# A change to a kernel

A Trainium2 kernel in Tile. Each change is traced through the code before it is run; then its result is given, and at the end why.

## The inputs

From the reference program:

~~~python
D_MODEL = 1024
BATCH = 1
SEQ = 512
DEPTH = 2
DEC_BATCH = 8
DEC_SEQ = 4
PAST_LEN = 4096
PAGE_SIZE = 128
N_META = 16
N_MIXERS = 2
N_GDN = (DEPTH + 1) // 2
N_RWKV = DEPTH // 2
GDN_HEADS = 8
GDN_DK = 128
GDN_DV = 128
GDN_QK = GDN_HEADS * GDN_DK
GDN_V = GDN_HEADS * GDN_DV
GDN_CONV = 4
GDN_CONV_DIM = 2 * GDN_QK + GDN_V
GDN_IN = GDN_CONV_DIM + GDN_V + 2 * GDN_HEADS
GDN_CHUNK = 64
RWKV_N = 64
RWKV_HEADS = D_MODEL // RWKV_N
DECAY_LORA = 64
AAA_LORA = 64
MV_LORA = 32
GATE_LORA = 160
D_FF = 2816
FFN_CONV = 3
RMS_EPS = 1e-6
L2_EPS = 1e-6
GN_EPS = 64e-5
kernel_name = 'hybrid_gdn_rwkv7_convffn_meta_step'
F32 = jnp.float32
_first_inputs = setup_inputs
_narrow_inputs = setup_inputs
~~~

The reference program's inputs, by name, type and shape:

~~~text
x_prompt: float32 [1, 512, 1024]
x_sample: float32 [8, 4, 1024]
state_gdn_S: float32 [1, 8, 8, 128, 128]
state_gdn_conv: float32 [1, 8, 3, 3072]
state_rwkv_S: float32 [1, 8, 16, 64, 64]
state_rwkv_shift: float32 [1, 8, 1024]
state_ffn_conv: float32 [2, 8, 2, 2816]
meta_tokens: float32 [16, 1024]
norm_mix: float32 [2, 1024]
norm_ffn: float32 [2, 1024]
norm_final: float32 [1024]
gdn_w_in: float32 [1, 1024, 4112]
gdn_conv_w: float32 [1, 4, 3072]
gdn_A_log: float32 [1, 8]
gdn_dt_bias: float32 [1, 8]
gdn_norm_w: float32 [1, 128]
gdn_w_out: float32 [1, 1024, 1024]
rwkv_mix: float32 [1, 6, 1024]
rwkv_wr: float32 [1, 1024, 1024]
rwkv_wk: float32 [1, 1024, 1024]
rwkv_wv: float32 [1, 1024, 1024]
rwkv_wo: float32 [1, 1024, 1024]
rwkv_w0: float32 [1, 1024]
rwkv_w1: float32 [1, 1024, 64]
rwkv_w2: float32 [1, 64, 1024]
rwkv_a0: float32 [1, 1024]
rwkv_a1: float32 [1, 1024, 64]
rwkv_a2: float32 [1, 64, 1024]
rwkv_g1: float32 [1, 1024, 160]
rwkv_g2: float32 [1, 160, 1024]
rwkv_k_k: float32 [1, 1024]
rwkv_k_a: float32 [1, 1024]
rwkv_r_k: float32 [1, 16, 64]
rwkv_ln_w: float32 [1, 1024]
rwkv_ln_b: float32 [1, 1024]
rwkv_v0: float32 [0, 1024]
rwkv_v1: float32 [0, 1024, 32]
rwkv_v2: float32 [0, 32, 1024]
ffn_w_up: float32 [2, 1024, 5632]
ffn_conv_w: float32 [2, 3, 2816]
ffn_w_down: float32 [2, 2816, 1024]
~~~

## The kernel

This version passes the check below. Parts that the changes do not touch are left out, as marked.

~~~python
import math
from contextlib import ExitStack
import numpy as np
import concourse.bass as bass
import concourse.tile as tile
from concourse import mybir
F32 = mybir.dt.float32
F32R = mybir.dt.float32r
I32 = mybir.dt.int32
AF = mybir.ActivationFunctionType
ALU = mybir.AluOpType
AX = mybir.AxisListType
PSUM = bass.MemoryType.PSUM
# ... lines 14 to 19 stand in the diff
KF = 22
NB = 8
class Env:
    invlag, invlag2, ls1, ls2 = 30.0, 40.0, 2.25, 2.0
    fair = 0
    d1, d2, d3, d4, a1 = 0.5, 0.5, 0.0, 0.0, 0
    def __init__(self, tc, stack, I, O):
        self.tc, self.nc, self.I, self.O = tc, tc.nc, I, O
        self.stack = stack
    def pool(self, name, bufs=1, space=None, stack=None):
        kw = {} if space is None else {"space": space}
        return (stack or self.stack).enter_context(self.tc.tile_pool(name=name, bufs=bufs, **kw))
def setup(E):
    nc = E.nc
    E.plan, E.ready = [], []
    E.const = E.pool("const")
    E.wp = E.pool("wp", WB)
    E.xp = E.pool("xp")
    E.pd = E.pool("pd", 2, PSUM)
    E.pv = E.const.tile([P, PV_N], F32, tag="pv", name="pv")
    nc.scalar.dma_start(out=E.pv, in_=E.I["pv"])
    E.cm = E.const.tile([P, CM_N], F32, tag="cm", name="cm")
    E.rest = E.const.tile([P, 48], F32, tag="rest", name="rest")
    nc.vector.tensor_scalar(E.rest, pvec(E, "mix", 0, 48), -1.0, 1.0, op0=ALU.mult, op1=ALU.add)
    E.ones = E.cm[:, CM["ones"]:CM["ones"] + P]
    E.ident = E.cm[:, CM["ident"]:CM["ident"] + P]
def pvec(E, name, j=0, n=1):
    return E.pv[:, PV[name] + j:PV[name] + j + n]
def load_piece(E, src, kt, M, lo_eng, R=P):
# ... lines 49 to 54 left out
    lo_eng.tensor_tensor(lo[:R, :kt, :M], raw[:R, :kt, :M], hi[:R, :kt, :M].bitcast(F32), op=ALU.subtract)
    return hi, lo
def load_stack(E, src, R, lo, tag):
# ... lines 58 to 62 left out
    nc.vector.tensor_tensor(hi[lo], raw[lo], hi[lo].bitcast(F32), op=ALU.subtract)
    return hi
def plan(E, src, kts, M=P, eng=None, R=P):
    k = 0
    for kt in kts:
        E.plan.append((src[:, k:k + kt, :], kt, M, eng or E.nc.vector, R))
        k += kt
def fetch(E):
    while len(E.ready) <= AHEAD and E.plan:
        a = E.plan.pop(0)
        E.ready.extend(a() if callable(a) else [load_piece(E, *a)])
def dense_g(E, kts, xs, split, M=P, hook=None, room=None):
    nc = E.nc
    ps = (room or E.pd).tile([P, 2, 512], F32, tag="pd", name="pd")
    halves = [(0, 0, split), (1, split, T)]
    K = sum(kts)
    k = 0
    for kt in kts:
        fetch(E)
        hi, lo = E.ready.pop(0)
        for kk in range(kt):
            xh, xl = xs[k]
            for w, x in ((hi, xh), (hi, xl), (lo, xh)):
                for b, c0, c1 in halves:
                    nc.tensor.matmul(ps[:M, b, :c1 - c0], lhsT=w[:, kk, :M], rhs=x[:, c0:c1],
                                     start=(k == 0 and w is hi and x is xh),
                                     stop=(k == K - 1 and w is lo))
            if hook is not None:
                hook(k)
            k += 1
            yield 0.715
    return ps
def dense_halves(E, kts, xs, split):
    nc = E.nc
    ps = E.pd.tile([P, 2, 512], F32, tag="pd", name="pd")
    w = []
    for kt in kts:
        fetch(E)
        hi, lo = E.ready.pop(0)
        w += [(hi[:, k, :], lo[:, k, :]) for k in range(kt)]
    for b, c0, c1 in ((0, 0, split), (1, split, T)):
        for k, ((hi, lo), (xh, xl)) in enumerate(zip(w, xs)):
            for i, (a, x) in enumerate(((hi, xh), (hi, xl), (lo, xh))):
                nc.tensor.matmul(ps[:, b, :c1 - c0], lhsT=a, rhs=x[:, c0:c1], start=(k == i == 0), stop=(k == len(xs) - 1 and i == 2))
    return ps
def dense(E, kts, xs, split, M=P, room=None):
    g = dense_g(E, kts, xs, split, M, None, room)
    while True:
        try:
            next(g)
        except StopIteration as e:
            return e.value
# ... lines 115 to 120 left out
    return E.xp.tile([P, KD, T], dtype, tag=f"big{ring}", name=name, bufs=2)
# ... lines 122 to 125 left out
def split_x(E, x, g, xh, xl):
    nc = E.nc
    if g is None:
        nc.scalar.activation(xh, x, AF.Copy)
        nc.vector.tensor_tensor(xl, x, xh.bitcast(F32), op=ALU.subtract)
    else:
        nc.scalar.activation(xh, x, AF.Copy, scale=g)
        nc.vector.scalar_tensor_tensor(xl, x, g, xh.bitcast(F32), op0=ALU.mult, op1=ALU.subtract)
class Norm:
    def __init__(self, E):
        self.E, self.n = E, 0
        self.acc = E.xp.tile([P, T], F32, tag="s", name="s", bufs=2)
    def add(self, x, tmp, spread=False):
        E, nc = self.E, self.E.nc
        if self.n == 0:
            sq = self.acc
        elif self.n < KD - 1:
            sq = tmp.tile([P, T], F32, tag="sq", name="sq")
        else:
            sq = self.last = E.xp.tile([P, T], F32, tag="s", name="sl", bufs=2)
        if spread and self.n % 2:
            nc.vector.tensor_tensor(sq, x, x, op=ALU.mult)
        else:
            nc.scalar.activation(sq, x, AF.Square)
        if 0 < self.n < KD - 1:
            nc.gpsimd.tensor_tensor(self.acc, self.acc, sq, op=ALU.add)
        self.n += 1
    def scale(self, bank):
        E, nc = self.E, self.E.nc
        ps = bank([8])
# ... lines 156 to 170 left out
def first_input(E):
    nc = E.nc
    with ExitStack() as st:
        tp = E.pool("x0", 2, stack=st)
        norm, pair = Norm(E), big_pair(E, "x", (0, 0))
        xs = [tp.tile([P, T], F32, tag="x", name="x", bufs=KD) for _ in range(KD)]
        for m in range(KD):
            nc.sync.dma_start(out=xs[m], in_=E.I["xT"][m])
            if m == 3:
                nc.sync.dma_start(out=E.cm, in_=E.I["cm"])
        for m in range(KD):
            split_x(E, xs[m], pvec(E, "norm_mix0", m), pair[0][:, m], pair[1][:, m])
            norm.add(xs[m], tp, True)
    return pair, norm
def plan_ffn(E, layer):
    for j in range(KF):
        plan(E, E.I["w_up"][layer, j], [KD])
        plan(E, E.I["w_up"][layer, KF + j], [KD])
    for m in range(KD):
        plan(E, E.I["w_down"][layer, m], [8, 8, 6])
def ffn(E, layer, xs, norm, ring, x_dram, sink):
    nc, I, O = E.nc, E.I, E.O
    with ExitStack() as st:
        ar = E.pool(f"ffn{layer}", 1, stack=st)
        tp = E.pool(f"ffnt{layer}", 2, stack=st)
        state = ar.tile([P, KF, 16], F32, tag="fst", name="fst")
        nc.sync.dma_start(out=state, in_=I["ffn_state"][layer])
# ... lines 198 to 201 left out
        for j in range(KF):
            ps = dense(E, [KD], xs, 296)
            if j == 0:
                s = norm.scale(bank)
# ... lines 206 to 216 left out
            wj = [pvec(E, f"ffn_conv{layer}", j * 3 + i) for i in range(3)]
# ... lines 218 to 225 left out
            ps = dense(E, [KD], xs, 280)
# ... lines 227 to 234 left out
            nc.vector.tensor_tensor(hl, h, hh.bitcast(F32), op=ALU.subtract)
            hs.append((hh, hl))
        nc.sync.dma_start(out=O["ffn_new"][layer], in_=news)
        for m in range(KD):
            xo = tp.tile([P, T], F32, tag="xo", name="xo")
            nc.sync.dma_start(out=xo, in_=x_dram[m])
            ps = dense(E, [8, 8, 6], hs, 280)
# ... lines 242 to 245 left out
def rsqrt(E, tp, out, x, shape, tag, rows=None):
# ... lines 247 to 249 left out
    if rows is not None:
# ... lines 251 to 258 left out
class Weave:
    def __init__(self, E, ls):
        self.tc, self.ls, self.fair = E.tc, ls, E.fair
        self.now, self.idle, self.slots, self.chains, self.banks = 0.0, 0.0, [], [], []
    def chain(self, g, delay=0.0, first=False, run=False, ahead=0):
        if run:
            delay += next(g)[1] * self.ls
        self.chains.insert(0 if first else len(self.chains), [g, self.now + delay, ahead])
    def step(self):
        self.banks = [t for t in self.banks if t > self.now]
        for c in sorted(self.chains, key=lambda c: c[1]) if self.fair else self.chains:
            if c[1] <= self.now and len(self.banks) <= 2:
# ... lines 271 to 280 left out
                if w is None:
# ... lines 282 to 287 left out
        while self.slots:
            gate, g = self.slots[0]
            if gate is not None:
                if not gate():
                    return False
                self.slots[0][0] = None
                if LOG:
                    print(f"{self.now:.0f} slot {g.__name__}")
# ... lines 296 to 298 left out
            except StopIteration:
                self.slots.pop(0)
        return False
    def run(self):
        while self.slots or self.chains:
# ... lines 304 to 308 left out
def tri_inverse(E, U, L, tmp, n, R, w=None):
    nc = E.nc
    nc.gpsimd.memset(L.rearrange("p a b -> p (a b)")[:n, 0:R * R:R + 1], -1.0)
    for i in range(R - 2, -1, -1):
        m = R - i
        c0 = i if w is None else 0
        k = m if w is None else w
        t = tmp[:n, :m * k].rearrange("p (a b) -> p a b", a=k)
# ... lines 317 to 319 left out
def plan_gdn(E):
    g = E.nc.gpsimd
    plan(E, E.I["w_ab"], [KD], 32)
    for m in (*range(8, 16), *range(8), *range(16, 32)):
        plan(E, E.I["w_in"][m], [KD], eng=None if m in (8, 9) else g)
    for m in range(KD):
        plan(E, E.I["gdn_out"][m], [KD])
def bank_of(pg):
    def bank(shape):
        t = pg.tile([P, 512], F32, tag="pg", name="pg")
# ... lines 330 to 337 left out
def gdn(E, xp, norm, x_dram, sink):
    nc, I, O = E.nc, E.I, E.O
    H = 8
    xs = tiles(xp)
    st = ExitStack()
    with st:
# ... lines 344 to 348 left out
        nc.sync.dma_start(out=gc, in_=I["gc"])
# ... lines 350 to 370 left out
        tp = E.pool("gdnt", 2, stack=stA)
        nc.gpsimd.memset(sq, 1.0)
        ps = dense(E, [KD], xs, 280, M=32)
        first = [dense(E, [KD], xs, 296)]
        s = norm.scale(bank_of(pq))
        first.append(dense(E, [KD], xs, 296, room=pe))
        ab = tp.tile([32, T], F32, tag="vT", name="ab")
        nc.vector.tensor_tensor(halves280(ab), ps[:32, :, :280], halves280(s[:32]), op=ALU.mult)
        W = Weave(E, E.ls1)
# ... lines 380 to 384 left out
        def gates():
# ... lines 386 to 393 left out
            nc.vector.tensor_tensor(g, abt[:, :, 0:8], pvec(E, "gdn_dt", 0, 8).unsqueeze(1).to_broadcast([P, 5, 8]), op=ALU.add)
            nc.scalar.activation(t1, g, AF.Abs)
            nc.scalar.activation(t1, t1, AF.Exp, scale=-1.0)
            nc.scalar.activation(beta, abt[:, :, 8:16], AF.Exp, scale=-1.0)
            ea = ar.tile([P, 8], F32, tag="ea", name="ea")
            nc.scalar.activation(ea, pvec(E, "gdn_A", 0, 8), AF.Exp)
            nc.vector.tensor_scalar(t2, t1, 1.0, None, op0=ALU.add)
            nc.scalar.activation(t3, t2, AF.Ln)
            nc.vector.scalar_tensor_tensor(t1, t2, -1.0, t1, op0=ALU.add, op1=ALU.subtract)
# ... lines 403 to 417 left out
            for i, e in ((0, eg), (1, esl)):
                nc.scalar.activation(e[:, 1:5, :], pq[:, i, 1:5, :], AF.Exp)
                nc.scalar.activation(e[:48, 0, :], pq[:48, i, 0, :], AF.Exp)
# ... lines 421 to 423 left out
            nc.scalar.activation(egl, pl, AF.Exp)
# ... lines 425 to 427 left out
            for h in range(H):
# ... lines 429 to 433 left out
                nc.scalar.activation(AQ[:, h, :, 1, :], pdm, AF.Exp)
# ... lines 435 to 443 left out
            nc.scalar.activation(AQ0[:, :, 1, :], pdm[:48], AF.Exp)
# ... lines 445 to 447 left out
        def conv_tile(m, out):
            conv_out(m, (yield from dense_g(E, [KD], xs, 296)), out)
        def conv_out(m, ps, out):
            stt = tp.tile([P, 8, 3], F32, tag="cst", name="cst")
            nc.sync.dma_start(out=stt, in_=I["gdn_state"][m])
# ... lines 453 to 465 left out
            cw = [pvec(E, "gdn_conv", m * 4 + i) for i in range(4)]
            ct = tp.tile([P, 584], F32, tag="ct", name="ct", bufs=1)
            nc.scalar.activation(cv, gp[:, 0:584], AF.Copy, scale=cw[0])
            nc.scalar.activation(ct, gp[:, 3:587], AF.Copy, scale=cw[3])
# ... lines 470 to 475 left out
        def slot_k(h):
            yield from conv_tile(8 + h, K[:, h, :])
            W.chain(ktokens(h), 5.0)
        def slot_q(h):
            yield from conv_tile(h, Q[:, h, :])
            W.chain(qtokens(h), 5.0)
# ... lines 482 to 492 left out
        def masked(X, h, i):
            while masks[0] <= h:
                yield None
            pa = bank([4, P])
            for c in range(4):
                o, n = col(1 + c)
                nc.tensor.matmul(pa[:, c, :], lhsT=K[:, h, o:o + n], rhs=X[:, h, o:o + n], start=True, stop=True)
            for c in range(4):
                a = AQ[:, h, c]
                nc.vector.scalar_tensor_tensor(a[:, i], pa[:, c], w[:, h, 1 + c:2 + c], a[:, 1], op0=ALU.mult, op1=ALU.mult)
            yield 0.9, 0.7, 1
            while masks[0] < 9:
                yield None
            pa = bank([48])
            nc.tensor.matmul(pa[:48], lhsT=K[:, h, 0:48], rhs=X[:, h, 0:48], start=True, stop=True)
            a = AQ0[:, h]
            nc.vector.scalar_tensor_tensor(a[:, i], pa[:48], w[:48, h, 0:1], a[:, 1], op0=ALU.mult, op1=ALU.mult)
            yield 0.1, 1.0, 1
        def ktokens(h):
            while not masks[0]:
# ... lines 513 to 539 left out
            if done[0] == 8:
# ... lines 541 to 543 left out
                W.chain(inverse(), 4.0)
        def qtokens(h):
            token_major(Q, h, 1)
            yield 0.5, 1.0, 2
            while done[0] <= h:
# ... lines 549 to 551 left out
        def inverse():
            Lt = ar.tile([P, 32, 32], F32, tag="zi", name="il", bufs=4)
            U = ar.tile([P, 32, 32], F32, tag="zi", name="iu", bufs=4)
            tmp = ar.tile([P, 1024], F32, tag="zi", name="it", bufs=4)
# ... lines 556 to 563 left out
            nc.sync.dma_start(out=U0, in_=I["ublk"])
            tri_inverse(E, U, Lt, tmp, P, 32)
            nc.sync.dma_start(out=UI.rearrange("j n i t -> (j n) i t"), in_=U)
            tri_inverse(E, U0, L0, tmp, 96, 16, 4)
# ... lines 568 to 577 left out
            for p in range(2):
                W.chain(merges(p))
        def merges(p):
# ... lines 581 to 595 left out
            for b0 in (0, 64):
# ... lines 597 to 600 left out
                nc.scalar.activation(Ap[r1, :, r2], pu[r1], AF.Copy, scale=-1.0)
                if b0 == 0:
# ... lines 603 to 605 left out
                    nc.scalar.activation(Tt[r2, :, 0:32], pt[r2], AF.Copy, scale=-1.0)
# ... lines 607 to 616 left out
            nc.scalar.activation(Ap[lo, :, up], pu[lo], AF.Copy, scale=-1.0)
            if p < 2:
                W.chain(merges(p + 2), 2.0)
            yield 0.95, 1.5, 1
        def slot_v(h):
            v = tp.tile([P, T], F32, tag="vT", name="vT")
            yield from conv_tile(16 + h, v)
            W.chain(vtokens(h, v), 5.0)
        def vtokens(h, v):
# ... lines 626 to 632 left out
            nc.scalar.activation(vtok0[:, h], p0[:48], AF.Copy, scale=nk[:48, h, 0:1])
            yield 0.5, 2.0, 2
        zs = []
        def slot_z(h):
            ps = yield from dense_g(E, [KD], xs, 280)
            if h % 2 == 0:
                zs.append(ar.tile([P, 2, T], F32, tag="zi", name="z", bufs=4))
# ... lines 640 to 642 left out
        for h in range(2):
            conv_out(8 + h, first[h], K[:, h, :])
        st0.close()
        bank = bank_of(E.pool("pg", 4, PSUM, stack=st))
        W.chain(gates(), 3.0)
        for h in range(2):
            W.chain(ktokens(h), 5.0)
        W.slots = [[None, f(h)] for f in (slot_k, slot_q, slot_v) for h in range(H)][2:]
        W.slots += [[None, slot_z(h)] for h in range(H)]
# ... lines 652 to 656 left out
        tp = E.pool("gdnr", 2, stack=stC)
# ... lines 658 to 669 left out
        nc.vector.tensor_tensor(ks0[r3], ktok0[r3], ks0[r3].bitcast(F32), op=ALU.subtract)
        ms = ar.tile([P, H, 5], F32, tag="ms", name="ms")
        nw = pvec(E, "gdn_norm", 0, 1)
# ... lines 673 to 677 left out
        def c0_load(h):
            S0s[h] = Xa[:, h % 4]
            nc.sync.dma_start(out=S0s[h], in_=I["gdn_S0"][h])
# ... lines 681 to 696 left out
        def c0_c(h):
# ... lines 698 to 704 left out
            nc.vector.tensor_tensor(ys[32:64], py[:32], ys[:32].bitcast(F32), op=ALU.subtract)
# ... lines 706 to 750 left out
        sg = samples()
        def finish(c, n, o, rows, tok):
# ... lines 753 to 756 left out
            eng = nc.vector if c == 4 else nc.gpsimd
            for hf in range(2):
                hs = slice(4 * hf, 4 * hf + 4)
                eng.tensor_tensor(tok[:, hs], tok[:, hs], rs[:rows, hs].unsqueeze(2).to_broadcast([rows, 4, P]), op=ALU.mult)
            for hf in range(2):
# ... lines 762 to 765 left out
                for p in range(2):
                    h = 4 * hf + 2 * p
                    nc.vector.scalar_tensor_tensor(K[:, h:h + 2, o:o + n], pt[:, 2 * p:2 * p + 2], nw,
# ... lines 769 to 774 left out
        for c in range(4):
# ... lines 776 to 780 left out
            for p in range(4):
# ... lines 782 to 791 left out
                next(sg, 0)
            for p in range(4):
# ... lines 794 to 798 left out
                next(sg, 0)
            for p in range(4):
# ... lines 801 to 812 left out
                next(sg, 0)
            if c:
                finish(c, P, col(c)[0], P, vtok[:, c - 1])
        for _ in sg:
# ... lines 817 to 826 left out
        tp = E.pool("gdno", 2, stack=st)
        ot = tiles(os_)
        for m in range(KD):
            xo = tp.tile([P, T], F32, tag="xo", name="xo")
            nc.sync.dma_start(out=xo, in_=x_dram[m])
            ps = dense_halves(E, [KD], ot, 280)
            nc.vector.tensor_tensor(halves280(xo), ps[:, :, :280], halves280(xo), op=ALU.add)
            sink(m, xo, tp)
KAP = math.exp(-0.5)
def plan_rwkv(E):
    g, I = E.nc.gpsimd, E.I
    for a in FIRST:
# ... lines 839 to 847 stand in the diff
    E.plan.append(lambda: [load_stack(E, I["w_g2b"], 96, slice(64, 96), "hi")])
    for i in range(2):
        for m in range(KD):
            plan(E, I["w_o"][m][:, 4 * i:4 * i + 4, :], [4])
def col64(c):
    return (0, 48) if c == 0 else (48 + 64 * (c - 1), 64)
def tri_inplace(E, X, tmp, n, R):
    nc = E.nc
    nc.gpsimd.memset(X.rearrange("p a b -> p (a b)")[:n, 0:R * R:R + 1], 1.0)
    N = tmp.shape[1]
    for i in range(R - 2, -1, -1):
        m = R - 1 - i
        step = min(m, N // m)
        for c1 in range(R, i + 1, -step):
            c0 = max(c1 - step, i + 1)
            m1, k = c1 - i - 1, c1 - c0
            t = tmp[:n, :m1 * k].rearrange("p (a b) -> p a b", a=k)
            nc.vector.tensor_tensor(t.rearrange("p n j -> p j n"), X[:n, i + 1:c1, c0:c1],
                                    X[:n, i, i + 1:c1].unsqueeze(2).to_broadcast([n, m1, k]), op=ALU.mult)
# ... lines 867 to 870 left out
def first_lora(E, name, parts):
    nc = E.nc
    M = parts[-1][1]
    raw, hi, lo = [E.wp.tile([P, KD, P], t, tag=g, name=g)[:, :, :M] for g, t in (("raw", F32), ("hi", F32R), ("lo", F32R))]
    nc.scalar.dma_start(out=raw, in_=E.I[name])
    for a, b, j, i in parts:
        mix = (E.rest if i == 0 else pvec(E, "mix", 0, 48))[:, 8 * j:8 * j + 8]
        nc.gpsimd.tensor_tensor(raw[:, :, a:b], raw[:, :, a:b], mix.unsqueeze(2).to_broadcast([P, KD, b - a]), op=ALU.mult)
    nc.scalar.activation(hi, raw, AF.Copy)
    nc.vector.tensor_tensor(lo, raw, hi.bitcast(F32), op=ALU.subtract)
    if name == "w_g1b":
        E.g1b = raw[:, :, 32:]
    return hi, lo
def rwkv(E, xp, norm, x_dram, sink):
    nc, I, O = E.nc, E.I, E.O
    st = ExitStack()
    with st:
        ar = E.pool("rw", 1, stack=st)
        dp = E.pool("rwd", 1, DRAM, stack=st)
        pg = E.pool("pr", 4, PSUM, stack=st)
        bank = bank_of(pg)
        KR = ar.tile([P, KD, 9, 2, 64], F32, tag="KR", name="KR")
        KB = ar.tile([P, KD, 9, 2, 64], F32, tag="KB", name="KB")
        for t in (KR, KB):
            for i in range(2):
                nc.gpsimd.memset(t[:, :, 0, i, 48:64], 0.0)
        el = ar.tile([P, KD, 17], F32, tag="el", name="el")
        ssq = ar.tile([P, 9, 16], F32, tag="ssq", name="ssq")
        nw = ar.tile([P, 9, 16], F32, tag="nw", name="nw")
        rc = ar.tile([P, RC_N], F32, tag="rc", name="rc")
        nc.sync.dma_start(out=rc, in_=I["rc"])
# ... lines 902 to 910 left out
        UI = dp.tile([2, 2, 8, 8, 32, 32], F32, tag="UI", name="UI")
        LI0 = dp.tile([2, 3, 8, 16, 16], F32, tag="LI0", name="LI0")
        UI0 = dp.tile([2, 3, 8, 16, 16], F32, tag="UI0", name="UI0")
        x2 = dp.tile([KD, P, T], F32, tag="x2", name="x2")
        W = Weave(E, E.ls2)
        B = {}
        up, dn = slice(64, 128), slice(0, 64)
        stT = ExitStack()
        tp = E.pool("rwt", 2, stack=stT)
        reset = tp.tile([P, 576], F32, tag="reset", name="reset", bufs=1)
        nc.sync.dma_start(out=reset, in_=I["reset"])
# ... lines 922 to 931 stand in the diff
        s = norm.scale(bank)
        def scaled(tag, ps, r=slice(0, P), bufs=2):
            n = r.stop - r.start
            t = tp.tile([P, 576], F32, tag=tag, name="lora", bufs=bufs)[:n, :T]
            nc.vector.tensor_tensor(halves280(t), ps[r, :, :280], halves280(s[:n]), op=ALU.mult)
            return t
        la, lg = scaled("sq", pa), scaled("th", pg, bufs=1)
        ps = dense(E, [KD], xs, 280, M=64)
        pz = bank([8])[:32]
        for k in range(KD):
            nc.tensor.matmul(pz, lhsT=E.g1b[:, k, :], rhs=shift[:, k, 0:8], start=(k == 0), stop=(k == KD - 1))
        lc, t = scaled("sg", ps, slice(0, 32), 1), scaled("sq", ps, slice(32, 64))
        nc.vector.tensor_copy(t[:, 3:28:4], pz[:, 1:8])
        nc.vector.tensor_tensor(lc[:, 0:1], lc[:, 0:1], pz[:, 0:1], op=ALU.add)
        nc.gpsimd.memset(t[:, 31:32], 0.0)
        nc.vector.tensor_tensor(lc[:, 1:], lc[:, 1:], t[:, :T - 1], op=ALU.add)
        def to_gate(t, i):
            n = t.shape[0]
            nc.scalar.activation(t, t, AF.Sigmoid)
            nc.sync.dma_start(out=gd[:n, i], in_=t)
        to_gate(lc, 1)
# ... lines 953 to 959 stand in the diff
            nc.vector.tensor_tensor(t[:, 0:1], t[:, 0:1], ps[:, 1, 279:280], op=ALU.add)
            nc.vector.tensor_tensor(t[:, 1:], t[:, 1:], l[:, :T - 1], op=ALU.add)
        before(la, pa, "sq", 2)
        th = [tp.tile([P, 576], F32R, tag=g, name=g, bufs=1)[:, :T] for g in ("tha", "dc")]
        tl = tp.tile([P, T], F32R, tag="thl", name="thl", bufs=1)
        for i, r in enumerate((dn, up)):
            nc.scalar.activation(th[i][r], la[r], AF.Copy if i == 0 else AF.Tanh)
            if i:
                nc.scalar.activation(la[r], la[r], AF.Tanh)
            nc.vector.tensor_tensor(tl[r], la[r], th[i][r].bitcast(F32), op=ALU.subtract)
            nc.scalar.activation(th[i][(up, dn)[i]], la[r], AF.Copy)
        XX, H = big(E, F32, "XX", 0), big(E, F32, "H", 1)
        for m in range(KD):
            nc.sync.dma_start(out=H[:, m], in_=x_dram[m])
            nc.vector.scalar_tensor_tensor(H[:, m], H[:, m], pvec(E, "norm_mix1", m), s, op0=ALU.mult, op1=ALU.mult)
            eng = nc.gpsimd if m % 2 else nc.vector
            eng.tensor_tensor(XX[:, m, 1:], H[:, m, :T - 1], H[:, m, 1:], op=ALU.subtract)
            nc.vector.tensor_tensor(XX[:, m, 0:33:4], shift[:, m], H[:, m, 0:33:4], op=ALU.subtract)
        nc.gpsimd.tensor_copy(shn[:, :, 0:8], H[:, :, 3:32:4])
        nc.gpsimd.tensor_copy(shn[:, :, 8], H[:, :, T - 1])
        nc.sync.dma_start(out=O["rwkv_sh"], in_=shn)
        def produce(j, k):
            t = tp.tile([P, T], F32, tag="mixed", name="mixed")
            nc.vector.scalar_tensor_tensor(t, XX[:, k], pvec(E, "mix", 8 * j + k), H[:, k], op0=ALU.mult, op1=ALU.add)
            nc.scalar.activation(xh[:, k], t, AF.Copy)
            eng = nc.gpsimd if k % 2 else nc.vector
            eng.tensor_tensor(xl[:, k], t, xh[:, k].bitcast(F32), op=ALU.subtract)
        while True:
            try:
                next(pg)
            except StopIteration as e:
                pg = e.value
                break
        before(lg, pg, "sq", 2)
        to_gate(lg, 0)
        def making(j):
            return lambda k: produce(j, k)
        def slot(evac, M=P, hook=None, split=280):
            ps = yield from dense_g(E, [KD], xs, split, M, hook)
            evac(ps[:, :, :280] if split == 280 else ps)
        def pieces(ps, t):
            f = ps.rearrange("p a b -> p (a b)")[:, 48:976].rearrange("p (a b) -> p a b", b=464)[:, :, :256]
            return ((ps[:, 0, :48], t[:, 0, :48]),
                    (f.rearrange("p a (b c) -> p a b c", c=64), t[:, 1:9].rearrange("p (a b) c -> p a b c", a=2)))
# ... lines 1004 to 1020 stand in the diff
                        nc.tensor.matmul(bs[b], lhsT=w[r, m, :], rhs=x[r, c0:c1], start=(x is not tl), stop=(x is tl))
                then(m, bs)
                yield 0.47, E.d4, 2
        def sigmoids(t, bs, bias):
            for a, b in ((bs[0][:, :48], t[:, 0, :48]), (bs[0][:, 48:], t[:, 1:5, :]), (bs[1], t[:, 5:9, :])):
# ... lines 1026 to 1071 stand in the diff
                        else:
                            nc.vector.scalar_tensor_tensor(b, a, sc, b, op0=ALU.mult, op1=ALU.mult)
                W.chain(sums(m, sq), 2.0)
            return f
        def sums(m, sq):
            pt = bank([9, 2])
            for c in range(9):
                o, n = col64(c)
                nc.tensor.matmul(pt[64:128, c, :], lhsT=sq[:, o:o + 64], rhs=blk2, start=True, stop=True)
            nc.vector.tensor_copy(ssq[64:128, :, 2 * m:2 * m + 2], pt[64:128])
            if m % 4 == 3:
                hs = slice(2 * m - 6, 2 * m + 2)
                q = ssq[64:128, :, hs]
                nc.vector.tensor_scalar(q, q, 1e-6, None, op0=ALU.add)
# ... lines 1086 to 1093 stand in the diff
        def chunks4(x):
            return x[:, :4096].rearrange("p (c h i t) -> p c h i t", c=4, h=8, i=2)
        def after_keys():
            stT.close()
            ap = E.pool("rwa", 1, stack=stA)
            xx = XX.rearrange("p k t -> p (k t)")
            B["lo"] = [chunks4(xx), None]
            A58 = ap.tile([P, 4096], F32, tag="A58", name="A")
            B["hi"] = [chunks4(A58), None]
            B["scr"] = [xx, A58]
            a0 = ap.tile([P, 2, 8, 48], F32, tag="A0", name="A0")
            A0[0] = (a0[:, 0], a0[:, 1])
            B["TY"] = ap.tile([P, 16, 32], F32, tag="TY", name="TY")
            B["prod"] = ap.tile([P, T], F32, tag="prod", name="prod")
            B["ks"] = ap.tile([P, 512], F32, tag="ks", name="ks")
            W.chain(rec(0), ahead=E.a1)
            W.chain(all_products(0))
            W.chain(ktokens(0))
            yield 0, 0, 0
# ... lines 1113 to 1122 left out
        def products(G, c):
            o, n = col64(c)
            pa = [bank([4, 2, 64]) for hh in range(2)]
            for u in range(4):
                for hh in range(2):
                    r = slice(64 * hh, 64 * hh + 64)
                    nc.tensor.matmul(pa[hh][:, u], lhsT=KB[r, 4 * G + u, c], rhs=KR[r, 4 * G + u, c], start=True, stop=True)
            for hh in range(2):
                if c == 0:
                    for i in range(2):
                        nc.vector.tensor_tensor(A0[G][i][:, hh::2], pa[hh][:, :, i, :n],
                                                mask0[:, i].unsqueeze(1).to_broadcast([P, 4, n]), op=ALU.mult)
                else:
                    nc.vector.tensor_tensor(A[G][c][:, hh::2], pa[hh],
                                            mask.rearrange("p (a b) -> p a b", a=2).unsqueeze(1).to_broadcast([P, 4, 2, n]), op=ALU.mult)
            L = A0[G][1][up] if c == 0 else A[G][c][up, :, 1, :]
            nc.gpsimd.tensor_tensor(L, L, ssq[up, c, 8 * G:8 * G + 8].unsqueeze(2).to_broadcast([64, 8, n]), op=ALU.mult)
            yield 1.72, E.d1, 2
        def to_inverse(G, c, L):
            if c == 0:
                for j in range(3):
                    r = slice(16 * j, 16 * j + 16)
                    nc.sync.dma_start(out=LI0[G, j].rearrange("h i t -> i h t"), in_=L[r, :, r])
                W.chain(inverse0(G), 3.0)
            else:
                for j in range(2):
                    r = slice(32 * j, 32 * j + 32)
                    nc.sync.dma_start(out=LI[G, j, c - 1].rearrange("h i t -> i h t"), in_=L[r, :, r])
# ... lines 1151 to 1156 stand in the diff
                for u in range(4):
                    for hh in range(2):
                        r = slice(64 * hh, 64 * hh + 64)
                        nc.tensor.matmul(pa[hh][up, u, :n], lhsT=KB[r, 4 * G + u, c, 1, :], rhs=KR[r, 4 * G + u, c, 1, :n], start=True, stop=True)
                L = E.xp.tile([P, T], F32, tag="s", name="L", bufs=2)[up, :512].rearrange("p (h t) -> p h t", h=8)[:, :, :n]
                mk = mask0[up, 1] if c == 0 else mask[up, 64:128]
                for hh in range(2):
                    nc.vector.tensor_tensor(L[:, hh::2], pa[hh][up, :, :n], mk.unsqueeze(1).to_broadcast([64, 4, n]), op=ALU.mult)
                nc.gpsimd.tensor_tensor(L, L, ssq[up, c, 8 * G:8 * G + 8].unsqueeze(2).to_broadcast([64, 8, n]), op=ALU.mult)
                to_inverse(G, c, L)
                yield 0.9, E.d2, 2
        prod_done, merged = [False, False], [set(), set()]
        def inverse(G):
            X, tmp = B["X"], B["tmp"]
            nc.sync.dma_start(out=X, in_=LI[G].rearrange("j c h i t -> (j c h) i t"))
            for _ in tri_inplace(E, X, tmp, P, 32):
# ... lines 1173 to 1175 left out
            while not prod_done[G]:
# ... lines 1177 to 1182 left out
            W.chain(merge(G, 0), first=True)
        def inverse0(G):
            X = B["X"].rearrange("p a b -> p (a b)")[:24, :256].rearrange("p (a b) -> p a b", a=16)
            nc.sync.dma_start(out=X, in_=LI0[G].rearrange("j h i t -> (j h) i t"))
            for _ in tri_inplace(E, X, B["tmp"], 24, 16):
# ... lines 1188 to 1190 left out
            while not prod_done[G]:
# ... lines 1192 to 1196 left out
        def merge(G, q):
# ... lines 1198 to 1210 left out
            nc.scalar.activation(Ac[r1, :, 1, 32:64], pu[r1], AF.Copy, scale=-1.0)
            yield 1.0, 0.5, 1
            merged[G].update((2 * q + 1, 2 * q + 2))
            if q < 3:
                W.chain(merge(G, q + 1), first=True)
        def ktokens(G):
            hp = slice(4 * G, 4 * G + 4)
            for c in range(9):
                pt = bank([4, P])
                kc = KB[:, hp, c].rearrange("p k i t -> p k (i t)")
                if c:
                    ks = B["ks"].rearrange("p (a b) -> p a b", a=4)
                    nc.gpsimd.tensor_tensor(ks, kc, el[:, hp, 8 + c:9 + c].to_broadcast([P, 4, P]), op=ALU.mult)
# ... lines 1224 to 1232 left out
            if G == 0:
                W.chain(ktokens(1))
        ktdone = [False, False]
        v = H
        def ev_v(m):
            def f(ps):
                nc.scalar.activation(halves280(v[:, m]), ps, AF.Copy)
                W.chain(vtokens(m), 2.0)
            return f
        def vtokens(m):
# ... lines 1243 to 1255 left out
            while plock:
                yield None
            plock.append(1)
            prod = B["prod"]
            nc.gpsimd.tensor_tensor(prod[:, :48], KR[:, m, 0, 0, :48], KB[:, m, 0, 0, :48], op=ALU.mult)
            nc.gpsimd.tensor_tensor(prod[:, 48:].rearrange("p (a b) -> p a b", b=64), KR[:, m, 1:9, 0, :], KB[:, m, 1:9, 0, :], op=ALU.mult)
            brk = ar.tile([P, P], F32, tag="brk", name="brk")
            nc.vector.tensor_scalar(brk, blk, pvec(E, "rw_rk", m), None, op0=ALU.mult)
# ... lines 1264 to 1272 left out
        zdone, plock = set(), []
        kbf = KB.rearrange("p k c i t -> p (k c i t)")
        G1 = kbf[:, 4608:4608 + KD * T].rearrange("p (k t) -> p k t", k=KD)
        gated, pending = [], []
        def gates():
            fetch(E)
            pieces = [E.ready.pop(0)]
            fetch(E)
            pieces.append(E.ready.pop(0))
            for b in range(2):
# ... lines 1283 to 1292 left out
                nc.vector.tensor_tensor(gl[:, 0], g0[:, 0], gh[:, 0].bitcast(F32), op=ALU.subtract)
                nc.vector.tensor_tensor(gh[r, 1], g0[r, 1], gh[r, 1].bitcast(F32), op=ALU.subtract)
                (hi, lo), w1 = pieces
                for m in range(KD):
                    ps = bank([280])
                    for w, x in ((hi, gh), (hi, gl), (lo, gh)):
                        nc.tensor.matmul(ps, lhsT=w[:, m, :], rhs=x[:, 0], start=(w is hi and x is gh), stop=False)
                    nc.tensor.matmul(ps, lhsT=w1[:96, m, :], rhs=gh[:96, 1], start=False, stop=True)
                    nc.scalar.activation(G1[:, m, hc], ps, AF.Copy, scale=pvec(E, "rw_lnw", m))
                    nc.vector.scalar_tensor_tensor(v[:, m, hc], v[:, m, hc], pvec(E, "rw_lnb", m), ps, op0=ALU.add, op1=ALU.mult)
                    yield 0.47
            gated.append(1)
# ... lines 1305 to 1311 left out
        def evac_SA(dst, ps, r, c, h0, n):
            nc.vector.tensor_tensor(dst.rearrange("p a (u d) -> p (a u) d", u=2), ps.rearrange("p a (u d) -> p (a u) d", u=2),
                                    nw[r, c, h0:h0 + n].unsqueeze(2).to_broadcast([r.stop - r.start, n, 64]), op=ALU.mult)
        def rec(G):
# ... lines 1316 to 1319 left out
            def scaled_S(e):
                nc.gpsimd.tensor_tensor(Se, S, el[:, hp, e:e + 1].to_broadcast([P, 4, P]), op=ALU.mult)
            while not (0 in merged[G] and ktdone[G] and zdone >= set(range(4 * G, 4 * G + 4))):
# ... lines 1323 to 1328 left out
            if G == 1:
                W.chain(samples(1))
# ... lines 1331 to 1344 left out
            while ylock[0]:
# ... lines 1346 to 1352 left out
            for r in (dn, up):
                nc.vector.tensor_tensor(S[r, :, r], ps[r, :, r], el[r, hp, 8:9].to_broadcast([64, 4, 64]), op=ALU.mult)
# ... lines 1355 to 1357 left out
            W.chain(outnorm(G, Y[0], a, 32, 16, KR[:, hp, 0, 0, 32:48], Y[1].rearrange("p a (u d) -> p a u d", u=2), 0), run=True)
            yield 1.3, 0.8, 2
            for c in range(1, 9):
                while c not in merged[G]:
# ... lines 1362 to 1364 left out
                for p in range(4):
                    nc.tensor.matmul(ps1[:, p, :], lhsT=KR[:, 4 * G + p, c].rearrange("p a b -> p (a b)"), rhs=S[:, p, :], start=(p == 0), stop=False)
# ... lines 1367 to 1377 left out
                while c % 2 and ylock[i]:
# ... lines 1379 to 1396 left out
                if c % 2 == 0:
                    o = col64(c - 1)[0]
                    W.chain(outnorm(G, Y[i], slice(0, P), o, P, KR[:, hp, c - 1:c + 1, 0, :], KR[:, hp, c - 1:c + 1, 0, :], i), run=True)
                if c == 4 and G == 0:
                    W.chain(samples(0))
            for hh, r in enumerate((dn, up)):
                nc.sync.dma_start(out=O["rwkv_Sp"][hp, hh].rearrange("p k d -> k p d"), in_=S[r, :, r])
            if G == 0:
                W.chain(rec(1), first=True, ahead=E.a1)
        def outnorm(G, Yt, r, o, n, t, room, lock):
# ... lines 1407 to 1411 left out
            nc.gpsimd.tensor_tensor(y, y, mu[r].unsqueeze(2).to_broadcast([n, 8, 64]), op=ALU.subtract)
# ... lines 1413 to 1430 left out
            else:
                nc.scalar.activation(t, py, AF.Copy)
                pending.append(lambda: finish(t))
            if lock is not None:
# ... lines 1435 to 1437 left out
        def samples(G):
# ... lines 1439 to 1449 left out
            def load(p):
                for r in (dn, up):
                    nc.sync.dma_start(out=S0b[r, :, r], in_=I["rwkv_S0"][p, r])
                nc.sync.dma_start(out=S0, in_=I["rwkv_S0"][p])
# ... lines 1454 to 1459 left out
            for q in range(4):
                p = 4 * G + q
                load(p)
                for i in range(2):
                    x = KR[:, p, 0, i, 0:32].rearrange("p (b t) -> p b t", t=4)
# ... lines 1465 to 1493 left out
                nc.gpsimd.tensor_tensor(S0, S0, el[:, p, 0:8].unsqueeze(2).to_broadcast([P, 8, 64]), op=ALU.mult)
                nc.sync.dma_start(out=O["rwkv_Ss"][p], in_=S0)
                yield 0.86, 0.5, 1
            W.chain(outnorm(G, ys, a, 0, 32, KR[:, 4 * G:4 * G + 4, 0, 0, 0:32],
# ... lines 1498 to 1502 left out
        def out_half():
            ot = split_half(0, big(E, F32R, "osA", 0))
            for m in range(KD):
                ps = yield from dense_g(E, [4], ot, 280)
                t = E.xp.tile([P, T], F32, tag="s", name="xs", bufs=2)
                nc.scalar.activation(halves280(t), ps[:, :, :280], AF.Copy)
                nc.sync.dma_start(out=x2[m], in_=t)
        def products2():
            second_room()
            for w in all_products(1):
                yield w[0]
        def seconds():
            for i, (r, f) in enumerate(((dn, ev_a), (up, ev_w))):
# ... lines 1516 to 1523 stand in the diff
        W.run()
        assert normed == [6, 6]
        stA.close()
        tp = E.pool("rwo", 2, stack=st)
        ot = split_half(1, big(E, F32R, "osB", 1))
        for m in range(KD):
            xo = tp.tile([P, T], F32, tag="xo", name="xo")
            xa = tp.tile([P, T], F32, tag="xa", name="xa")
            nc.sync.dma_start(out=xo, in_=x_dram[m])
            nc.sync.dma_start(out=xa, in_=x2[m])
            nc.gpsimd.tensor_tensor(xo, xo, xa, op=ALU.add)
            ps = dense(E, [4], ot, 280)
# ... lines 1536 to 1539 left out
def layout():
    global PV_N, CM_N, RC_N, GC_N
    n = 0
    for name, w in (("eps", 1), ("norm_mix0", 8), ("norm_mix1", 8), ("norm_ffn0", 8), ("norm_ffn1", 8), ("norm_final", 8),
                    ("ffn_conv0", 66), ("ffn_conv1", 66), ("gdn_conv", 96), ("gdn_dt", 8), ("gdn_A", 8), ("gdn_norm", 1),
                    ("mix", 48), ("rw_w0", 8), ("rw_a0", 8), ("rw_kk", 8), ("rw_ka", 8), ("rw_rk", 8),
# ... lines 1546 to 1569 left out
def tile_w(W):
    K, M = W.shape
    return np.ascontiguousarray(W.reshape(K // P, P, M // P, P).transpose(2, 1, 0, 3))
def prep(a):
# ... lines 1574 to 1592 left out
    for n, k in (("rw_w0", "rwkv_w0"), ("rw_a0", "rwkv_a0"), ("rw_kk", "rwkv_k_k"), ("rw_ka", "rwkv_k_a"),
# ... lines 1594 to 1656 left out
def body(nc, tc, I, O):
    with ExitStack() as st:
        E = Env(tc, st, I, O)
# ... lines 1660 to 1666 left out
        def to_pair(pair, norm, gain, dram):
            def sink(m, x, tp):
                nc.sync.dma_start(out=dram[m], in_=x)
                norm.add(x, tp)
                split_x(E, x, pvec(E, gain, m), pair[0][:, m], pair[1][:, m])
            return sink
        def to_tile(t, norm, gain, dram):
            def sink(m, x, tp):
                if dram is not None:
                    nc.sync.dma_start(out=dram[m], in_=x)
                norm.add(x, tp)
                nc.scalar.activation(t[:, m], x, AF.Copy, scale=pvec(E, gain, m))
# ... lines 1679 to 1681 left out
        def then(make, ring, gain, dram):
            def sink(m, x, tp):
                if m == 0:
                    n = Norm(E)
                    if make is big_pair:
# ... lines 1687 to 1694 left out
        gdn(E, p0, n0, I["xT"], then(big_pair, (0, 1), "norm_ffn0", res[0]))
# ... lines 1696 to 1699 left out
        s = later["n"].scale(bank_of(E.pool("pf", 3, PSUM)))
        tp = E.pool("fin", 3)
        for m in range(KD):
            y = tp.tile([P, T], F32, tag="y", name="y")
            eng = nc.gpsimd if m % 3 == 2 else nc.vector
            eng.tensor_tensor(y, x[:, m], s, op=ALU.mult)
            nc.sync.dma_start(out=O["y"][m], in_=y)
def kernel(**inputs):
# ... lines 1708 to 1711 left out
    I = {k: nc.dram_tensor(k, v.shape, F32, kind="ExternalInput").ap() for k, v in arrays.items()}
    O = {k: nc.dram_tensor("out_" + k, v, F32, kind="ExternalOutput").ap() for k, v in OUTS.items()}
    with tile.TileContext(nc, schedule_with_timeline_sim=True) as tc:
        body(nc, tc, I, O)
# ... lines 1716 to 1720 left out
    sh = r["rwkv_sh"].transpose(1, 0, 2).reshape(1024, 9)
    fn = r["ffn_new"].transpose(0, 2, 1, 3).reshape(2, KF * P, 18)
    return (c(y[48:])[None], c(y[:32]).reshape(8, 4, 1024),
            c(r["gdn_Sp"])[None, None], c(cv[:, 24:].T)[None, None],
            c(r["rwkv_Sp"].reshape(16, 64, 64).transpose(0, 2, 1))[None, None], c(sh[:, 8])[None, None],
# ... lines 1726 to 1728 left out
            c(sh[:, :8].T)[None], c(fn[:, :, :16].reshape(2, KF * P, 8, 2).transpose(0, 2, 3, 1)))
~~~

## The check

Each version is built for the chip and then run in the instruction-level simulator with its race detector on. The run must end, and the outputs must be finite and agree with the reference within bounds. A version can fail by a data race, a semaphore race, a deadlock, NaN or inf, wrong values, a read of memory that it has not written, or a refusal by the build. The simulator fills memory that was never written with NaN and refuses most reads of bytes that still belong to an earlier tile. Tile gives a tile its slot at its first write; tiles of one tag take their slots in the order in which the code first writes them, while other ready work may be reordered; a deadlock over slots is found when the kernel is built.

## Change 1, to the kernel above

~~~diff
--- before.py
+++ after.py
@@ -14,6 +14,7 @@
 DRAM = bass.MemoryType.DRAM
 P = 128
 AHEAD, WB = 1, 2
+NRAW = 4
 T = 560
 NS = 32
 KD = 8
@@ -839,9 +840,7 @@
         E.plan.append(lambda a=a: [first_lora(E, *a)])
     E.plan.append(lambda: [load_stack(E, I["w_a2"], P, slice(64, 128), "hi")])
     E.plan.append(lambda: [load_stack(E, I["w_w2"], P, slice(0, 64), "lo")])
-    for m in range(KD):
-        plan(E, I["w_r"][m], [KD], eng=g)
-    for n in ("w_k", "w_v"):
+    for n in ("w_k", "w_r", "w_v"):
         for m in range(KD):
             plan(E, I[n][m], [KD], eng=g)
     plan(E, I["w_g2a"], [KD], eng=g)
@@ -922,10 +921,10 @@
         shift = tp.tile([P, KD, 9], F32, tag="shift", name="shift", bufs=1)
         nc.gpsimd.memset(shift[:, :, 8:9], 0.0)
         nc.sync.dma_start(out=shift[:, :, 0:8], in_=I["rwkv_shift"])
-        sh = [tp.tile([P, KD, 9], F32R, tag=f"sh{i}", name="sh", bufs=1) for i in range(2)]
+        sh = [x.rearrange("p a b -> p (a b)")[:, :72].rearrange("p (a b) -> p a b", b=9).bitcast(F32R) for x in (ssq, nw)]
         nc.scalar.activation(sh[0], shift, AF.Copy)
         nc.vector.tensor_tensor(sh[1], shift, sh[0].bitcast(F32), op=ALU.subtract)
-        shn = tp.tile([P, KD, 9], F32, tag="shn", name="shn", bufs=1)
+        shn = el[:, :, 0:9]
         xs = tiles(xp)
         xh, xl = xp
         pa, pg = [dense(E, [KD], xs, 280) for _ in range(2)]
@@ -953,7 +952,7 @@
         for x, y in zip(xp, sh):
             nc.gpsimd.tensor_copy(x[:, :, 3:32:4], y[:, :, 1:9])
             nc.gpsimd.tensor_copy(x[:, :, T - 1:T], y[:, :, 0:1])
-        pa, pg = dense(E, [KD], xs, 280), dense_g(E, [KD], xs, 280, hook=lambda k: produce(0, k))
+        pa, pg = dense(E, [KD], xs, 280), dense_g(E, [KD], xs, 280, hook=lambda k: produce(2, k))
         def before(t, ps, tag, n):
             l = scaled(tag, ps, bufs=n)
             nc.scalar.activation(l[:, 3:32:4], ps[:, 0, 3:32:4], AF.Copy)
@@ -1004,17 +1003,14 @@
         def ev_r(m):
             def f(ps):
                 for a, b in pieces(ps, KR[:, m, :, 0, :]):
-                    if m < 4:
-                        nc.vector.tensor_copy(b, a)
-                    else:
-                        nc.vector.tensor_tensor(b, a, b, op=ALU.mult)
-                if m == 3:
-                    assert decayed
-                    for k in range(4):
-                        decays(k)
+                    nc.vector.tensor_tensor(b, a, b, op=ALU.mult)
+                if m == KD - 1:
+                    W.chain(after_keys(), first=True)
             return f
         def second(i, rows, w, then):
-            for m in range(KD):
+            for m in (range(KD) if i == 0 else (*range(NRAW, KD), *range(NRAW))):
+                while i and m < NRAW and m not in raws:
+                    yield None
                 bs = [bank([304]), bank([256])]
                 for x, r in ((th[i], slice(0, P)), (tl, rows)):
                     for b, c0, c1 in ((0, 0, 304), (1, 304, T)):
@@ -1026,46 +1022,57 @@
                 nc.scalar.activation(b, a if len(b.shape) == 2 else a.rearrange("p (a b) -> p a b", b=64), AF.Sigmoid, bias=bias)
         def ev_a(m, bs):
             sigmoids(KB[:, m, :, 1, :], bs, pvec(E, "rw_a0", m))
-        decayed = []
+        decayed, raws, sgs = set(), set(), {}
+        def tmp(tag):
+            return tp.tile([P, 9, 64], F32, tag=tag, name=tag, bufs=1)
         def ev_w(m, bs):
-            sigmoids(KB[:, m, :, 0, :], bs, pvec(E, "rw_w0", m))
-            if m == KD - 1:
-                for k in range(4, KD):
-                    decays(k)
-                decayed.append(1)
+            sgs[m] = tmp(("sg", "th")[m % 2])
+            nc.gpsimd.memset(sgs[m][:, 0, 48:64], 0.0)
+            sigmoids(sgs[m], bs, pvec(E, "rw_w0", m))
+            decays(m)
         B["X"] = ar.tile([P, 32, 32], F32, tag="X", name="X")
         B["tmp"] = ar.tile([P, 384], F32, tag="tri", name="tri")
         ka1 = ar.tile([P, KD], F32, tag="ka1", name="ka1")
         nc.vector.tensor_scalar(ka1, pvec(E, "rw_ka", 0, KD), -1.0, 1.0, op0=ALU.mult, op1=ALU.add)
         def decays(m):
-            def tmp(tag, bufs):
-                return tp.tile([P, 9, 64], F32, tag=tag, name=tag, bufs=bufs)
-            sg, c = tmp("sg", 1), tmp("dc", 1)
             r, kx, e2, a = KR[:, m, :, 0, :], KR[:, m, :, 1, :], KB[:, m, :, 0, :], KB[:, m, :, 1, :]
-            e1 = c if m < 4 else r
-            nc.scalar.activation(sg, e2, AF.Copy)
+            sg, c = sgs.pop(m), tmp(("tha", "cs")[m % 2])
             nc.vector.tensor_tensor_scan(c.rearrange("p a b -> p (a b)"), reset, sg.rearrange("p a b -> p (a b)"), 0.0,
                                          op0=ALU.mult, op1=ALU.add)
-            nc.gpsimd.tensor_tensor(sg, c, sg, op=ALU.subtract)
-            nc.scalar.activation(kx, sg, AF.Exp, scale=-KAP)
+            nc.gpsimd.tensor_tensor(kx, c, sg, op=ALU.subtract)
+            nc.scalar.activation(kx, kx, AF.Exp, scale=-KAP)
             nc.scalar.activation(e2, c, AF.Exp, scale=KAP)
-            nc.scalar.activation(e1, c, AF.Exp, scale=-KAP)
-            nc.gpsimd.tensor_copy(el[:, m, 0:8], e1[:, 0, 3:32:4])
-            nc.gpsimd.tensor_copy(el[:, m, 8:9], e1[:, 0, 47:48])
-            nc.gpsimd.tensor_copy(el[:, m, 9:17], e1[:, 1:9, 63])
-            if m < 4:
-                nc.vector.tensor_tensor(r, r, e1, op=ALU.mult)
-            m1 = tmp("sg", 1)
-            nc.vector.tensor_scalar(m1, a, pvec(E, "rw_ka", m), ka1[:, m:m + 1], op0=ALU.mult, op1=ALU.add)
+            if m >= NRAW:
+                nc.scalar.activation(r, c, AF.Exp, scale=-KAP)
             nc.gpsimd.tensor_tensor(a, a, e2, op=ALU.mult)
-            nc.vector.tensor_tensor(e2, e2, m1, op=ALU.mult)
+            nc.scalar.activation(e2, e2, AF.Copy, scale=ka1[:, m:m + 1])
+            nc.vector.scalar_tensor_tensor(e2, a, pvec(E, "rw_ka", m), e2, op0=ALU.mult, op1=ALU.add)
+            if m < NRAW:
+                for t, sc in scales(m):
+                    if sc is None:
+                        nc.gpsimd.tensor_tensor(t, t, r, op=ALU.mult)
+                    else:
+                        nc.vector.scalar_tensor_tensor(t, r, sc, t, op0=ALU.mult, op1=ALU.mult)
+                nc.scalar.activation(r, c, AF.Exp, scale=-KAP)
+            nc.gpsimd.tensor_copy(el[:, m, 0:8], r[:, 0, 3:32:4])
+            nc.gpsimd.tensor_copy(el[:, m, 8:9], r[:, 0, 47:48])
+            nc.gpsimd.tensor_copy(el[:, m, 9:17], r[:, 1:9, 63])
+            decayed.add(m)
+        def scales(m):
+            kk = pvec(E, "rw_kk", m)
+            return (KR[:, m, :, 1, :], kk), (KB[:, m, :, 0, :], None), (KB[:, m, :, 1, :], kk)
         def ev_k(m):
             def f(ps):
                 kk = pvec(E, "rw_kk", m)
                 sq = tp.tile([P, 576], F32, tag="sq", name="sq")[:, :T]
                 nc.scalar.activation(sq[:, :304], ps[:, 0, :304], AF.Square, scale=kk)
                 nc.scalar.activation(sq[:, 304:], ps[:, 1, :256], AF.Square, scale=kk)
-                for t, sc in ((KR[:, m, :, 1, :], kk), (KB[:, m, :, 0, :], None), (KB[:, m, :, 1, :], kk)):
+                if m < NRAW:
+                    for a, b in pieces(ps, KR[:, m, :, 0, :]):
+                        nc.vector.tensor_copy(b, a)
+                    raws.add(m)
+                for t, sc in scales(m) if m >= NRAW else ():
+                    assert m in decayed
                     for a, b in pieces(ps, t):
                         if sc is None:
                             nc.vector.tensor_tensor(b, a, b, op=ALU.mult)
@@ -1086,8 +1093,6 @@
                 nc.vector.reciprocal(q, q)
                 nc.vector.tensor_scalar(nw[64:128, :, hs], q, -1.0, None, op0=ALU.mult)
                 W.chain(early(m // 4))
-                if m == KD - 1:
-                    W.chain(after_keys(), first=True)
             yield 0.6, 0.5, 1
         stA = ExitStack()
         A, A0 = [{}, {}], [None, None]
@@ -1151,6 +1156,8 @@
                 if c == 8:
                     W.chain(inverse(G), 3.0)
         def early(G):
+            while not decayed >= set(range(4 * G, 4 * G + 4)):
+                yield None
             for c in range(9):
                 n = col64(c)[1]
                 pa = [bank([4, 64]) for hh in range(2)]
@@ -1516,8 +1523,8 @@
                 fetch(E)
                 yield from second(i, r, E.ready.pop(0), f)
         W.chain(seconds())
-        W.slots = [[None, slot(ev_r(m), hook=making(2) if m == 7 else None, split=304)] for m in range(KD)]
-        W.slots += [[None, slot(ev_k(m), hook=making(3) if m == 7 else None, split=304)] for m in range(KD)]
+        W.slots = [[None, slot(ev_k(m), hook=making(0) if m == 7 else None, split=304)] for m in range(KD)]
+        W.slots += [[None, slot(ev_r(m), hook=making(3) if m == 7 else None, split=304)] for m in range(KD)]
         W.slots += [[None, slot(ev_v(m))] for m in range(KD)]
         W.slots += [[None, products2()], [lambda: all(ktdone) and len(zdone) == KD and prod_done[1], gates()],
                     [lambda: normed[0] == 6 and bool(gated) and bool(merged[1]), out_half()]]
~~~

### Trace

1. The diff, hunk by hunk.
- Constants: `NRAW = 4` is added.
- `plan_rwkv`: the weight order becomes w_k, w_r, w_v. It touches `E.plan` and tags raw/hi/lo of `wp`.
- `sh` becomes float32r views of the first 72 columns of `ssq` and `nw`. `shn` becomes `el[:, :, 0:9]`. Tags sh0, sh1 and shn leave `tp`.
- The hook on `pg` produces mix 2 instead of mix 0.
- `ev_r` always multiplies into `KR[:, m, :, 0, :]` and chains `after_keys` at m=7. `second(1)` runs m=4..7 and then 0..3, gated on `raws`.
- `ev_w` writes its sigmoid into a tile of tag sg or th. `decays` takes `c` from tag tha or cs. `ev_k` parks raw k in the r slot for m<4.
- `sums` no longer chains `after_keys`.
- `early` waits on `decayed`.
- The slots run ev_k (hook mix 0 at m=7), then ev_r (hook mix 3), then ev_v.

2. Do weights and inputs still pair up? The old code used mix 0 with w_r, mix 2 with w_k and mix 3 with w_v. The new code produces mix 2 before the first slot, mix 0 during `ev_k(7)` and mix 3 during `ev_r(7)`, which matches the new plan order. `seconds` pops `w_a2` and then `w_w2` from the same `E.ready` list as the slots. In the old code `assert decayed` held at slot 3, but the pops depend only on when `second(0)` ends, and its loop is still `range(KD)` with the same yields. The slots pop the same number of pieces at the same cost, so the pop order is as before. The body of `Weave.step` is partly left out.

3. Is the arithmetic the same? Old values: kx = exp(-KAP(c-sg)), a' = a·e2, e2' = e2·(a·ka + ka1). New values: `e2 = e2*ka1`, then `e2 = a*ka + e2` with a already a·e2, giving a·e2·ka + e2·ka1. These agree. For m<4, `scales(m)` multiplies kx, e2 and a by raw k held in `r`, with `kk` on two of them. After that `r` is overwritten by exp(-KAP·c). `ev_r` then multiplies the projection into it. For m≥4, `r` gets the exponential first and `ev_k` does the scaling from PSUM. The `el` copies come after `r` holds the exponential in both cases.

4. Are the pad columns 48:64 of chunk 0 written before they are read? The new `sgs[m]` tile gets `memset(sgs[m][:, 0, 48:64], 0.0)` before the scan reads all 576 columns. `sigmoids` fills the other 560. `r` and `a` have their pads zeroed by the memsets on KR and KB. For m<4 the full-width product with `r` gives pads of 0, which is finite. `products` cuts to `:n`.

5. Does `assert m in decayed` hold at `ev_k(4)`? Each slot advances the clock 8 × 0.715 = 5.72, so `ev_k(4)` evaluates near 28.6 or later. The old code had finished all sixteen steps of `seconds` by the end of slot 3, near 22.9. In the new order, m=4..7 are steps 9 to 12, so they are done earlier still. m=0..3 wait on `raws`, which fills at about 5.7, 11.4, 17.2 and 22.9. `ev_r(0)` comes at slot 8, near 51, long after `decayed` is full. The assertion closes.

6. Can tile slots deadlock? Tags sg (`lc`), th (`lg`) and tha (`th[0]`) each have one buffer.
- `lc` is released after `to_gate(lc, 1)`.
- `lg` is released after `to_gate(lg, 0)`. Both come before `W.run()`.
- `th[0]` is read only by `second(0)`, which ends before `decays(4)` takes tag tha.
- `th[1]` keeps tag dc through `second(1)`, and nothing else now takes dc. The old `decays` took it only after m=7.
- Each `sg` and `c` tile is used only inside one `ev_w` call, so the next tile of the tag waits only on earlier code.

No cycle appears in these tags.

7. Does SBUF still fit? Tag cs adds 9·64·4 = 2304 bytes per partition. Three tags of 8·9·4 = 288 bytes leave, 864 bytes in all. The net growth is about 1440 bytes. That the author moved those three small tiles suggests the space is tight. The total cannot be formed, because several tiles are in lines left out.

8. Is the aliasing of `sh` and `shn` ordered?
- `shn` is written and then read by the store to `O["rwkv_sh"]`. `decays` later overwrites `el[:, m, 0:9]`. This is one tile, and Tile tracks the write-after-read on it, so the overwrite waits for the DMA.
- `ssq` holds 9·16 = 144 columns, so the 72-column view is inside it. The `sh` views are read by the two `gpsimd.tensor_copy` lines before `sums` writes `ssq[64:128]` and `nw[64:128]`.
- `sh[0].bitcast(F32)` returns to the tile's own type.
- The new operand is an activation and a vector write whose output is a float32r bitcast of a float32 tile. Both types are 4 bytes, so alignment holds. No matmul reads these views; only the GpSimd copies into `xp` do. Whether the builder accepts a float32r view of a float32 tile, the Trainium skill does not say.

9. Is the move of `after_keys` safe? It calls `stT.close()`, which ends `tp`. Every `tp.tile()` call must be traced by then.
- `produce(3, k)` is the hook in `slot(ev_r(7))` and finishes before `evac` chains `after_keys`.
- `sums(7)` lies about eight slots earlier, and all `decays` calls lie earlier still.
- `after_keys` reuses `XX`, whose last reader is that same `produce(3, ·)`.
- `products` reads `KR[r, 4G+u, c]` with both halves, and all `ev_r` calls have been traced by then.

10. Does starting `early` sooner relative to `after_keys` break anything? `early(0)` is chained at `sums(3)` and now waits for `decayed` to hold 0..3, which is the point where KB and KR index 1 are final for m<4. For G=1, `ev_k(4..7)` did the scaling before `sums(7)`. `inverse` and `inverse0` use `B["X"]` and `B["tmp"]`, both allocated before the weave, and then spin on `prod_done[G]`. `inverse(1)` could be traced while `inverse(0)` still waits for `prod_done[0]`, and both use `B["X"]`. In `inverse`, left-out lines stand between the `tri_inplace` loop and the `prod_done` wait, which leaves room for the store to `UI` first. Most of the lines around `X` (1173 to 1196) are left out.

11. Are the new instructions legal on their engines? `gpsimd.tensor_tensor(kx, c, sg)` and `gpsimd.tensor_tensor(t, t, r)` use SBUF operands only. The vector ops have all inputs starting at partition 0. The `tensor_copy(b, a)` reads one PSUM operand. The activation with `scale=ka1[:, m:m+1]` uses an fp32 pointer scalar. Cross-engine and same-engine waits come from Tile's tracking of these tiles.

12. Weighing. The printed lines show no certain fault. Three risks remain unresolved: the SBUF total after tag cs, the builder's treatment of the float32r views, and the unseen sharing of `B["X"]`. The riskiest new access among the printed lines is the scan's full read of the fresh `sgs[m]` tile, which `nc.gpsimd.memset(sgs[m][:, 0, 48:64], 0.0)` closes. The forecast is a pass, with a build refusal as the likeliest alternative.

Verdict before the run: it passes the check (chance of passing: 62 in 100).

### Result

The version passed the check.

## Why change 1 passed

A near version read memory that it had not written, or went out of bounds:

~~~text
RuntimeError: Attempt to read data for sbuf tensor sg_10038 (id: 882) accessed memory that's potentially conflicting with
  - oS_4545 (line 791, 
~~~

From that version to this one:

~~~diff
--- before.py
+++ after.py
@@ -1028,6 +1028,5 @@
         def ev_w(m, bs):
             sgs[m] = tmp(("sg", "th")[m % 2])
-            if m < 2:
-                nc.gpsimd.memset(sgs[m][:, 0, 48:64], 0.0)
+            nc.gpsimd.memset(sgs[m][:, 0, 48:64], 0.0)
             sigmoids(sgs[m], bs, pvec(E, "rw_w0", m))
             decays(m)
~~~

The riskiest place is the fresh tile in `ev_w`. The change moves the sigmoid out of `KB`, whose chunk-0 pad columns were zeroed once by `nc.gpsimd.memset(t[:, :, 0, i, 48:64], 0.0)`, into `sgs[m] = tmp(("sg", "th")[m % 2])`. `sigmoids` writes 48 + 4·64 + 4·64 = 560 of the 576 columns. The `tensor_tensor_scan` and `tensor_tensor(kx, c, sg)` in `decays` read all 576. The unconditional `nc.gpsimd.memset(sgs[m][:, 0, 48:64], 0.0)` writes the other 16 under each new tile's name.

The rule comes from the check: most reads of bytes that still belong to an earlier tile are refused.

The near version guards that memset with `if m < 2`. `second` runs m = 4, 5, 6, 7 before 0 to 3, so the first tile of tag `sg` (m = 4) gets no memset. The previous tile of that tag, `lc`, wrote partitions 0 to 31 only, so the pad bytes on the other partitions can still belong to an older tile. The message names the read of `sg_10038` against `oS_4545`. The reader is likely the scan at m = 4; the message does not name the instruction. On a chip the stale pad would enter the running sum `c`. Its effect on the outputs is not run.

The trace in hindsight. Step 4 decided it, naming the memset that fills columns 48:64 before the scan; step 12 ranked that access first.

Step 5's numbers stand, counting the slots alone: `yield 0.715` gives 5.72 per slot, so `ev_k(4)` evacuates near 5 × 5.72 = 28.6 and `ev_r(0)` near 9 × 5.72 = 51.5.

Step 6 is false in "read only by `second(0)`": the subtraction that builds `tl` also reads `th[0]`. Step 8 is false in "only the GpSimd copies into `xp` do": the vector subtraction that writes `sh[1]` also reads `sh[0]`. Both reads come before the weave, so the conclusions hold.

Steps 2 and 5 rested on the left-out body of `Weave.step`, and step 10 on left-out lines around `B["X"]`. The pass settles, for the build and simulator, the space after tag `cs`, the float32r views of `ssq` and `nw`, `assert m in decayed`, and the sharing of `B["X"]`.

To carry over. When a change moves partly written data from a once-zeroed buffer into a pool tile taken anew on each trip, check that every column a full-width read covers is written under each new tile, on every trip and in the loop's real order.
